# A change to a kernel

A Trainium2 kernel in Tile. Each change is traced through the code before it is run; then its result is given, and at the end why.

## The inputs

From the reference program:

~~~python
D_MODEL = 1024
BATCH = 1
SEQ = 256
DEPTH = 1
N_META = 16
DN_HEADS = 4
DN_HEAD_DIM = 128
DN_WIDTH = DN_HEADS * DN_HEAD_DIM
DN_CONV = 4
DN_CHUNK = 64
SB_HEADS = 8
SB_HEAD_DIM = 64
SB_WIDTH = SB_HEADS * SB_HEAD_DIM
SB_BLOCK = 128
N_BRANCH = 2
IN_COLS = 4 * DN_WIDTH + 2 * DN_HEADS + 3 * SB_WIDTH + N_BRANCH * D_MODEL
SPLIT_POINTS = [3 * DN_WIDTH, 4 * DN_WIDTH, 4 * DN_WIDTH + DN_HEADS, 4 * DN_WIDTH + 2 * DN_HEADS,
                4 * DN_WIDTH + 2 * DN_HEADS + 3 * SB_WIDTH]
COL_DN_V0 = 2 * DN_WIDTH
COL_SB_V0 = 4 * DN_WIDTH + 2 * DN_HEADS + 2 * SB_WIDTH
N_GROUPS = 4
EXPERTS_PER_GROUP = 8
TOP_K_IN_GROUP = 2
EXPERT_FF = 256
DEEPNORM_ALPHA = (2.0 * DEPTH) ** 0.25
DEEPNORM_BETA = (8.0 * DEPTH) ** -0.25
LN_EPS = 1e-5
RMS_EPS = 1e-6
DEPTH_2 = 2
N_MIXERS = 3
N_HEADS = 8
HEAD_DIM = D_MODEL // N_HEADS
ROT_DIM = HEAD_DIM // 4
ROPE_THETA = 500000.0
MOBA_BLOCK = 256
MOBA_TOPK = 3
Q_CHUNK = 16
POOL_WINDOWS = (2, 4, 8, 16)
CONV_WIDTH = 3
def setup_inputs(seed=0):
    out = dict(first_inputs(seed))
    for name, value in second_inputs(seed + 1).items():
        if name != "x":
            out[name + "_2"] = value
    return out
def setup_inputs(seed=0):
    import zlib
    import numpy as np
    out = dict(_drawn_inputs(seed))
    spreads = {}
    factors = {'b_gate': 8.0,
     'dn_norm_g': 7.009,
     'router_group_b': 8.0,
     'router_expert_b': 8.0,
     'norm_mix_2': 4.647,
     'norm_final_2': 22.976,
     'norm_mlp_2': 7.479,
     'pool_scale_2': 8.0}
    for name, (base, spread) in spreads.items():
        noise = np.random.default_rng([zlib.crc32(name.encode()), seed]).standard_normal(out[name].shape)
        drawn = base * np.exp(spread * noise) if base else spread * noise
        out[name] = __import__('jax').numpy.asarray(drawn.astype(out[name].dtype))
    for name, factor in factors.items():
        out[name] = (out[name] * factor).astype(out[name].dtype)
    return out
~~~

## The kernel

This version passes the check below. Parts that the changes do not touch are left out, as marked.

~~~python
from contextlib import ExitStack, nullcontext
import numpy as np
import concourse.bass as bass
import concourse.tile as tile
from concourse import mybir
from concourse.bass import ds
from concourse._compat import with_exitstack
F32 = mybir.dt.float32
F32R = mybir.dt.float32r
I32 = mybir.dt.int32
AF = mybir.ActivationFunctionType
OP = mybir.AluOpType
AX = mybir.AxisListType
PSUM = bass.MemoryType.PSUM
D = 1024
SEQ = 256
META = 16
T = META + SEQ
H = 4
SBH = 8
NG = 8
CAP = 32
LATE = 8
RS_AT = 6
FILL_SPEC = "0123"
N_STICKS = 2
G_PRE = ()
FRONT = 2
SPARE_AT = 3
ROT_AT = 5
# ... lines 31 to 37 stand in the diff
N_LAST2 = 4
N_RING = 5
N_RING2 = 6
# ... lines 41 to 50 stand in the diff
BIG = 1e30
WINDOWS = (2, 4, 8, 16)
def _consts():
    p = np.arange(128)
    i = p[None, :]
    j = p[:, None]
    parts = {}
    parts["ident"] = np.eye(128)
    parts["ones"] = np.ones((128, 128))
    parts["strict"] = np.where(i > j, 1.0, 0.0)
    tri = np.where(i <= j, 0.0, NEG)
    parts["iota"] = np.broadcast_to(np.arange(32.0) - 1000.0, (128, 32))
    parts["rev4"] = np.broadcast_to(4.0 - np.arange(4.0), (128, 4))
    parts["eid"] = np.broadcast_to(np.concatenate([np.arange(32) // 4, np.arange(32) % 4]).astype(float), (128, 64))
    fr = np.float32(500000.0) ** (-np.arange(0, 32, 2, dtype=np.float32) / np.float32(32.0))
    parts["freq"] = np.broadcast_to(fr[None].astype(np.float32), (128, 16))
    parts["nincl"] = np.where(i >= j, 0.0, NEG)
    for s in (1, 2, 4, 8, 16, 32, 64):
        same = (i // (2 * s)) == (j // (2 * s))
# ... lines 70 to 110 left out
def _fill_order():
# ... lines 112 to 115 left out
    for c in FILL_SPEC:
        o += sb[int(c)] if c in "0123" else [zs.pop(0)] if c == "z" else [g.pop(0)]
# ... lines 118 to 123 left out
STILL = [False] * 24 + [True] * 8 + [u for u in UP for _ in range(2)] + [True] * 2 + [u for u in UP for _ in range(2)]
SHIFT = 24
_VCOLS = {}
# ... lines 127 to 135 left out
def _rows():
    o = 0
    for n, w in (("ln_emb_g", D), ("ln_emb_b", D), ("ln1_g", D), ("ln1_b", D), ("ln2_g", D), ("ln2_b", D),
                 ("norm_final", D), ("dn_norm_g", 128), ("rb", 36)):
# ... lines 140 to 143 left out
def host_arrays(inp):
# ... lines 145 to 200 left out
    def mlp(up, down):
        u = pair(wst(up), 2).reshape(8, 2, 128, 2048)
        d = down.reshape(8, 2, 2, 128, 1024).transpose(0, 1, 3, 2, 4).reshape(8, 2, 128, 2048)
# ... lines 204 to 215 left out
def tile_hybrid_block(ctx: ExitStack, tc: tile.TileContext, A, out, dump=None, stop=99):
    nc = tc.nc
    V, S, G, PE = nc.vector, nc.scalar, nc.gpsimd, nc.tensor
# ... lines 219 to 221 left out
    ring = ctx.enter_context(tc.tile_pool(name="ring", bufs=N_RING))
# ... lines 223 to 225 left out
    act1 = ctx.enter_context(tc.tile_pool(name="act1", bufs=1))
# ... lines 227 to 231 left out
    def C(n, p=slice(0, 128)):
        o, w = _COFF[n]
        return cst[p, o:o + w] if o < _NPERM else cpre[p, o - _NPERM:o - _NPERM + w]
    def col(n, i):
        o, _ = _VCOLS[n]
        return colv[:, o + i:o + i + 1]
    def row(n, pool, tag="row"):
        o, w = _ROWS[n]
        t = pool if tag is None else pool.tile([128, w], F32, tag=tag, name="row_" + n)
# ... lines 241 to 247 left out
    def split_into(hi, lo, src, sub=None, after=(None, None)):
        with tc.issue_after(after[0].ins) if after[0] else nullcontext():
            S.copy(hi, src)
        with tc.issue_after(after[1].ins) if after[1] else nullcontext():
            (sub or V).tensor_tensor(lo, src, hi.bitcast(F32), op=OP.subtract)
    class Stream:
# ... lines 254 to 257 left out
        def load(self, n):
            while self.got < min(n, self.n):
                self.raw.append(load_chunk(self.dram, self.got))
                self.got += 1
        def split(self):
            i, q = divmod(self.i, 2)
            self.i += 1
            if q == 0:
                self.load(i + N_RING)
                self.cur = self.raw.pop(0)
            s = slice(q * 1024, q * 1024 + 1024)
# ... lines 269 to 276 left out
            split_into(wh, wl, self.cur[:, s], G if self.i - 1 in self.g_halves else V, self.after)
            self.q.append((wh, wl))
        def ahead(self):
            while self.i < 2 * self.n and len(self.q) < self.depth:
                self.split()
        def half(self):
            self.ahead()
            return self.q.pop(0)
# ... lines 285 to 294 left out
    def ws_front(stream, ms, xh, xl, width, fn, newbank):
        ws = [stream.half() for _ in ms]
        ps_ = [newbank() for _ in ms]
        for k in range(8):
            o = slice(k * 128, k * 128 + 128)
            for (wh, wl), p in zip(ws, ps_):
                PE.matmul(p[:, :width], wh[:, o], xh[:, k, :], start=k == 0, stop=False)
                PE.matmul(p[:, :width], wl[:, o], xh[:, k, :], start=False, stop=False)
        for m, (wh, wl), p in zip(ms, ws, ps_):
            for k in range(8):
                o = slice(k * 128, k * 128 + 128)
                PE.matmul(p[:, :width], wh[:, o], xl[:, k, :], start=False, stop=k == 7)
            fn(m, p)
    def xs_half(stream, k0, nk, xh, xl, banks, t0=0):
        wh, wl = stream.half()
        for k in (k0, k0 + 1):
            w1 = wh[:, (k - k0) * 512:(k - k0 + 1) * 512]
            w2 = wl[:, (k - k0) * 512:(k - k0 + 1) * 512]
            for c in range(2):
                tsl = slice(t0 + c * 128, t0 + c * 128 + 128)
# ... lines 315 to 317 left out
    def xs_front(stream, n, nk, xh, xl, banks):
        ws = [stream.half() for _ in range(n)]
        for part in range(2):
            for i, k in [(k // 2, k) for k in range(2 * n)]:
                w = ws[i][part][:, k % 2 * 512:k % 2 * 512 + 512]
                for x_ in (xh,) if part else (xh, xl):
                    for c in range(2):
                        PE.matmul(banks[c], x_[:, k, c * 128:c * 128 + 128], w, start=k == 0 and not part and x_ is xh,
                                  stop=part == 1 and k == nk - 1)
# ... lines 327 to 334 left out
        V.tensor_scalar(ti, x.bitcast(I32), 1, None, op0=OP.arith_shift_right)
        V.tensor_scalar(y.bitcast(I32), ti, -1.0, float(0x5F1FFFF9), op0=OP.mult, op1=OP.add)
        V.tensor_tensor(t, y, y, op=OP.mult)
        V.tensor_tensor(t, t, x, op=OP.mult)
        V.scalar_tensor_tensor(z, t, -RS_A, y, op0=OP.add, op1=OP.mult)
        V.tensor_tensor(t, z, z, op=OP.mult)
        V.tensor_tensor(t, t, x, op=OP.mult)
        V.tensor_scalar(y, t, RS_Q[0], RS_Q[1], op0=OP.mult, op1=OP.add)
        V.tensor_tensor(y, y, t, op=OP.mult)
        V.scalar_tensor_tensor(y, y, RS_Q[2], z, op0=OP.add, op1=OP.mult)
# ... lines 345 to 349 left out
        V.tensor_scalar(ti, x.bitcast(I32), 1, None, op0=OP.arith_shift_right)
        V.tensor_scalar(y.bitcast(I32), ti, -1.0, float(0x5F1FFFF9), op0=OP.mult, op1=OP.add)
        V.scalar_tensor_tensor(t, y, x, y, op0=OP.mult, op1=OP.mult)
        V.scalar_tensor_tensor(z, t, -RS_A, y, op0=OP.add, op1=OP.mult)
        V.scalar_tensor_tensor(t, z, x, z, op0=OP.mult, op1=OP.mult)
        V.tensor_scalar(y, t, RS_Q[0], RS_Q[1], op0=OP.mult, op1=OP.add)
        V.tensor_tensor(y, y, t, op=OP.mult)
        V.scalar_tensor_tensor(y, y, RS_Q[2], z, op0=OP.add, op1=OP.mult)
        return y
    def moments(mv, s):
        s = s if isinstance(s, list) else [s[:, 0:512], s[:, 512:1024]]
# ... lines 361 to 371 left out
    def rescale(dst, src, mu, r, by_s):
        if not by_s:
            return V.tensor_scalar(dst, src, mu, r, op0=OP.subtract, op1=OP.mult)
        else:
            nm = small.tile([128, 1], F32, tag="nm", name="nm")[:dst.shape[0]]
            V.scalar_tensor_tensor(nm, mu, -1.0, r, op0=OP.mult, op1=OP.mult)
            return S.activation(dst, src, AF.Identity, bias=nm, scale=r)
    v3 = lambda t: t.rearrange("p (h d) -> p h d", d=128)
    HS = [slice(h * 128, (h + 1) * 128) for h in range(4)]
    h0 = act1.tile([128, 2, D], F32, tag="rowsA", name="h0")
    px = ctx.enter_context(ExitStack())
    pre = px.enter_context(tc.tile_pool(name="pre", bufs=1))
    ps = ctx.enter_context(tc.tile_pool(name="ps", bufs=8, space=PSUM))
    mixx = px.enter_context(ExitStack())
    mix = mixx.enter_context(tc.tile_pool(name="mix", bufs=1, side="right"))
    def bank(name="bank"):
        return ps.tile([128, 512], F32, tag="bank", name=name)
    def warm(n):
        p = bank()
        for _ in range(n):
            PE.matmul(p[:, :128], ident, ident, start=True, stop=True)
    hh = pre.tile([128, 8, T], F32R, tag="hh", name="hh")
    hl = pre.tile([128, 8, T], F32R, tag="hl", name="hl")
# ... lines 395 to 420 left out
    ident = C("ident")
# ... lines 422 to 432 left out
    wpre.after = (None, front)
    wpre.split()
    wpre.after = (None, None)
    pk = [bank("pk") for _ in range(4)]
    pm = bank("pk")
# ... lines 438 to 482 left out
        V.scalar_tensor_tensor(cv(m), cv(m), 1.0, ac, op0=OP.add, op1=OP.mult)
# ... lines 484 to 511 left out
        V.tensor_tensor(w3(XT), bc("ident"), w3(t0), op=OP.subtract)
# ... lines 513 to 545 left out
    def delta():
# ... lines 547 to 576 left out
        rk = rsqrt(ssk, (128, 12))
# ... lines 578 to 676 left out
        PE.transpose(p[:, 0:128], mk, ident)
        PE.transpose(p[:, 128:256], mv_, ident)
        S.copy(mrow, p[:, :256].rearrange("p (a d) -> p a d", d=128))
        XTs = [None] * 3
        live = [0, 1, 2]
        while live:
            for i in list(live):
                r = next(gens[i])
                if r is not None:
# ... lines 686 to 693 left out
        V.tensor_tensor(v3(vb), vd[:, None, :].to_broadcast([128, 4, 128]),
                        C("hmask")[:, :, None].to_broadcast([128, 4, 128]), op=OP.mult)
# ... lines 696 to 750 left out
        ofin.append(oraw)
    ofin = []
    def stick(j, sb):
        vrow = v_of[j % 2].rearrange("p (a d) -> p a d", d=128)
        p = bank()
        for i, (a, b) in enumerate(CH):
            PE.transpose(p[:b - a, HS[i]], sb[:, 2, a:b], ident)
        zz_ = [bank(), bank()]
        hps = [slice(0, 64), slice(64, 128)]
# ... lines 760 to 764 left out
        for h in range(2):
            V.scalar_tensor_tensor(zs[:, h, :], zz_[h][:, :416], 0.125, C("sbmask"), op0=OP.mult, op1=OP.add)
        S.activation(e, zs, AF.Abs)
        S.activation(e, e, AF.Exp, scale=-1.0)
        S.activation(e, e, AF.Ln, bias=1.0)
        yield
        V.scalar_tensor_tensor(e, zs, 0.0, e, op0=OP.max, op1=OP.add)
# ... lines 772 to 775 left out
        G.tensor_tensor(zs, zs, e, op=OP.subtract)
# ... lines 777 to 780 left out
        for h in range(2):
            pt = bank()
            for i, a in enumerate((16, 160, 288)):
                PE.transpose(pt[:, HS[i]], zs[:, h, a:a + 128], ident)
            for i, a in enumerate((0, 144)):
                PE.transpose(pt0[:16, h * 256 + i * 128:h * 256 + i * 128 + 128], zs[:, h, a:a + 16], ident)
# ... lines 787 to 798 left out
    def gate(m):
        ws_half(wpre, m, 8, hh[:, :, META:], hl[:, :, META:], SEQ,
                lambda m_, p: S.activation(gT(m_), p[:, :SEQ], AF.Tanh, bias=col("bgate", m_), scale=0.5), bank)
    def sb_evac(m, p):
        V.scalar_tensor_tensor(gT(8 + m), gT(8 + m), 1.0, p[:, :SEQ], op0=OP.add, op1=OP.mult)
    def fill():
        sb = None
        pz2 = [None, None]
        for kind, m in FILL:
            if kind == "sb":
# ... lines 809 to 811 left out
                ws_half(wpre, m, 8, hh[:, :, o:], hl[:, :, o:], T - o, lambda m_, p: S.copy(sb[:, m_ % 3, o:], p[:, :T - o]),
                        bank)
                if m % 3 == 2:
                    sticks.append(stick(m // 3, sb))
            elif kind == "z":
                if m == 0:
                    pz2 = [bank(), bank()]
                xs_half(wpre, 2 * m, 8, hh, hl, pz2, META)
                if m == 3:
                    for c in range(2):
                        zt = mix.tile([128, 512], F32, tag="zt", name="zt")
                        S.activation(zt, pz2[c], AF.Tanh, scale=0.5)
                        V.scalar_tensor_tensor(zr[:, c, :], zt, 1.0, pz2[c], op0=OP.add, op1=OP.mult)
                        G.tensor_tensor(v3(zr[:, c, :]), v3(zr[:, c, :]), gdn[:, None, :].to_broadcast([128, 4, 128]),
# ... lines 826 to 829 left out
    def router_weights():
        t = mix.tile([128, 2, 288], F32, tag="zt", name="wr2")
        k36 = lambda a: a.rearrange("p (k n) -> p k n", n=36)
        for q, n in enumerate(("ln1g", "ln1b")):
            o = _VCOLS[n][0]
            V.tensor_tensor(k36(t[:, q, :]), k36(wrt), colv[:, o:o + 8, None].to_broadcast([128, 8, 36]), op=OP.mult)
            p = bank()
            PE.matmul(p[:, :288], C("ones"), t[:, q, :], start=True, stop=True)
            V.tensor_reduce(rcb[:, q, :], p[:, :288].rearrange("p (k n) -> p n k", n=36), axis=AX.X, op=OP.add)
        V.tensor_scalar(rcb[:, 0, :], rcb[:, 0, :], 1.0 / D, None, op0=OP.mult)
        V.tensor_tensor(rcb[:, 1, :], rcb[:, 1, :], rb, op=OP.add)
        V.tensor_tensor(k36(wrt), k36(t[:, 0, :]), rcb[:, None, 0, :].to_broadcast([128, 8, 36]), op=OP.subtract)
    exq = []
    exn, sn = [0], [0]
    ring2, ring3 = [[[None] for _ in range(n)] for n in (N_RING2, N_RING3)]
# ... lines 845 to 847 left out
    def slot():
        j = sn[0] % n_slots
        sn[0] += 1
        pool, tag = places[j]
        return (pool[0] if isinstance(pool, list) else pool).tile([128, 2048], F32, tag=tag, name="wexp")
    def prefetch(n):
        while exn[0] < 99 and len(exq) < n and sn[0] - n_slots < (exq[0][0] if exq else sn[0]):
            if ring3[0][0] is None and sn[0] >= 4 + N_RING2:
# ... lines 856 to 858 left out
            num, t = sn[0], slot()
            with tc.issue_after(last_load[0].ins) if last_load[0] else nullcontext():
                if 0 <= i - 12 * SPARE_AT < 3:
                    last_load[0] = spare_load[0](t, i - 12 * SPARE_AT)
                else:
                    g, k = divmod(i if i < 12 * SPARE_AT else i - 3, 12)
                    last_load[0] = nc.sync.dma_start(t, A["wexp"][g, k].rearrange("p e n -> p (e n)"))
            exq.append((num, t))
    last_load, spare_load = [None], [None]
# ... lines 868 to 870 left out
    ws_front(wpre, DN_ORDER[:FRONT], hh, hl, T, dn_evac, bank)
    for n, m in enumerate(DN_ORDER):
        if n >= FRONT:
            ws_half(wpre, m, 8, hh, hl, T, dn_evac, bank)
        if n == 1:
            ab_columns()
        for _ in range(DN_STEPS.count(n)):
# ... lines 878 to 885 left out
    while m_on or f_on or sticks:
        if it == 2:
            router_weights()
        if it >= 8:
            with tc.issue_after(mark["DVE"].ins):
# ... lines 891 to 900 left out
    for c in range(2):
        V.tensor_tensor(oraw[:, c, :], oraw[:, c, :], zr[:, c, :], op=OP.mult)
        p = bank()
        for h in range(4):
            PE.transpose(p[:, HS[h]], oraw[:, c, HS[h]], ident)
# ... lines 906 to 919 left out
    ml = pre.tile([128, 8, SEQ], F32R, tag="hl", name="ml")
    def dn_merge(m, p):
        V.scalar_tensor_tensor(gT(m), gT(m), 1.0, p[:, :SEQ], op0=OP.add, op1=OP.mult)
        G.tensor_tensor(gT(m), gT(m), gT(8 + m), op=OP.add)
        S.activation(mh[:, m, :], gT(m), AF.Copy, scale=0.5)
# ... lines 925 to 933 left out
    def mixed(c):
        for n in range(2):
            sl = (slice(None), c, slice(n * 512, n * 512 + 512))
            V.scalar_tensor_tensor(h0[sl], h0[sl], ALPHA, pw[n][c], op0=OP.mult, op1=OP.add)
    px.close()
    bank2 = bank4 = bank
    def accs():
        return [[bank("acc") for _ in range(2)] for _ in range(2)]
# ... lines 942 to 948 left out
    def affine(i, dst, src, g, b):
        if i % 2:
            V.tensor_scalar(dst, src, g, b, op0=OP.mult, op1=OP.add)
        else:
            S.activation(dst, src, AF.Identity, bias=b, scale=g)
    mx = ctx.enter_context(ExitStack())
    moe = mx.enter_context(tc.tile_pool(name="moe", bufs=1, reuse_waits="tile"))
    for i in range(N_RING3):
        ring3[i][0] = mx.enter_context(tc.tile_pool(name=f"ring3_{i}", bufs=1, reuse_waits="tile"))
    hT = ring.tile([128, 2, 8, 128], F32, tag="w", name="hT")
    L = moe.tile([128, 2, 36], F32, tag="t2", name="L")
    for c in range(2):
        mixed(c)
        for kq in range(2):
            p = bank()
            for k in range(4):
                PE.transpose(p[:, HS[k]], h0[:, c, (kq * 4 + k) * 128:(kq * 4 + k + 1) * 128], ident)
            S.copy(hT[:, c, kq * 4:kq * 4 + 4, :], v3(p))
    st1 = [ln_stats(h0[:, c, :]) for c in range(2)]
    for c in range(2):
        pl = bank()
        for k in range(8):
            PE.matmul(pl[:, :36], hT[:, c, k, :], wrt[:, k * 36:(k + 1) * 36], start=k == 0, stop=k == 7)
        V.scalar_tensor_tensor(L[:, c, :], pl[:, :36], st1[c][1], rcb[:, 1, :], op0=OP.mult, op1=OP.add)
    warm(WARM)
    for c in range(2):
        rescale(h0[:, c, :], h0[:, c, :], *st1[c], True)
    def rt(shape, name, dt=F32, **kw):
        return moe.tile([128] + shape, dt, name=name, **kw)
    def tt(o, a, b, op):
        V.tensor_tensor(o, a, b, op=op)
# ... lines 980 to 982 left out
    tt(gd, L[:, :, 0:4], gm.to_broadcast([128, 2, 4]), OP.subtract)
    goh = rt([2, 4], "goh")
    V.scalar_tensor_tensor(goh, gd, -(2.0 ** -25), C("rev4")[:, None, :].to_broadcast([128, 2, 4]),
                           op0=OP.is_ge, op1=OP.mult)
    gm2 = rt([2, 1], "gm2")
    V.tensor_reduce(gm2, goh, axis=AX.X, op=OP.max)
# ... lines 989 to 991 left out
    tt(sel, L[:, :, 4:36].rearrange("p c (g e) -> p c g e", e=8), goh[:, :, :, None].to_broadcast([128, 2, 4, 8]), OP.add)
    top = rt([2, 8], "top")
    tix = rt([2, 8], "tix", mybir.dt.uint32)
    for c in range(2):
        V.max(top[:, c, :], sel[:, c].rearrange("p g e -> p (g e)"))
    for c in range(2):
        V.max_index(tix[:, c, :], top[:, c, :], sel[:, c].rearrange("p g e -> p (g e)"))
    tf = rt([2, 2, 1], "tf")
    V.tensor_scalar(tf[:, :, :, 0], tix[:, :, 0:2], -1000.0, None, op0=OP.add)
    oh = rt([2, 2, 32], "oh", tag="ysh")
    for c in range(2):
        tt(oh[:, c], C("iota")[:, None, :].to_broadcast([128, 2, 32]), tf[:, c].to_broadcast([128, 2, 32]), OP.is_equal)
    msk = rt([2, 32], "msk")
    tt(msk, oh[:, :, 0, :], oh[:, :, 1, :], OP.add)
    msk_ = msk.rearrange("p c e -> p (c e)")
    pr = bank4()
    PE.matmul(pr[:, 0:64], C("strict"), msk_, start=True, stop=False)
    PE.matmul(pr[:, 32:64], C("ones"), msk_[:, 0:32], start=False, stop=True)
# ... lines 1010 to 1018 stand in the diff
    S.activation(ge_, gd, AF.Exp)
    gs = rt([2, 1], "gs")
    V.tensor_reduce(gs, ge_, axis=AX.X, op=OP.add)
    w2 = rt([2, 2, 1], "w2")
    tt(w2[:, :, 1, :], top[:, :, 1:2], top[:, :, 0:1], OP.subtract)
    S.activation(w2[:, :, 1, :], w2[:, :, 1, :], AF.Exp)
    wd = rt([2, 1], "wd")
    V.scalar_tensor_tensor(wd, w2[:, :, 1, :], 1.0, gs, op0=OP.add, op1=OP.mult)
    V.reciprocal(w2[:, :, 0, :], wd)
    tt(w2[:, :, 1, :], w2[:, :, 1, :], w2[:, :, 0, :], OP.mult)
    for c in range(2):
        tt(oh[:, c], oh[:, c], w2[:, c].to_broadcast([128, 2, 32]), OP.mult)
    cmb = rt([2, 32], "cmb")
    tt(cmb, oh[:, :, 0, :], oh[:, :, 1, :], OP.add)
    ci = rt([32], "ci")
    cx = rt([32], "cx")
    ctr = rt([1], "ctr")
    n_ext = moe.tile([1, 1], I32, name="n_ext")
    def count_blocks():
# ... lines 1038 to 1040 left out
        PE.matmul(pc_[:, 0:32], C("ones"), msk_[:, 0:32], start=True, stop=False)
        PE.matmul(pc_[:, 0:32], C("ones"), msk_[:, 32:64], start=False, stop=True)
        V.tensor_copy(cnt, pc_[:, 0:32])
        V.tensor_scalar(nb, cnt, float(CAP), None, op0=OP.is_gt)
        for m_ in range(2, SEQ // CAP):
            V.scalar_tensor_tensor(nb, cnt, float(CAP * m_), nb, op0=OP.is_gt, op1=OP.add)
        V.tensor_tensor_scan(ci, nb, nb, 0.0, op0=OP.add, op1=OP.bypass)
        tt(cx, ci, nb, OP.subtract)
        V.tensor_scalar(n_ext, ci[0:1, 31:32], -1.0, 0.0, op0=OP.add, op1=OP.max)
        V.memset(ctr, 0.0)
    prefetch(n_slots)
    def gather(g, Gt):
        xt = moe.tile([128, 8, 128], F32, tag="xt", name="xt")
        def part(k0, k1):
            p = bank2()
            for k in range(k0, k1):
                for c in range(2):
                    PE.matmul(p[:, (k - k0) * 128:(k - k0 + 1) * 128], h0[:, c, k * 128:(k + 1) * 128], Gt[:, c, :],
                              start=c == 0, stop=c == 1)
            for k in range(k0, k1):
                affine(k, xt[:, k, :], p[:, (k - k0) * 128:(k - k0 + 1) * 128], col("ln1g", k), col("ln1b", k))
        return xt, part
    xt, part0 = gather(0, G0)
    gathered = list(zip((0,) + PARTS, PARTS))
    part0(*gathered.pop(0))
    ya = None
    pos_i = moe.tile([128, 2], I32, name="pos_i")
    nc.sync.dma_start(pos_i, A["pos"])
    trig = perm.tile([128, 2, 2, 16], F32, name="trig")
    def rotation():
        pos = moe.tile([128, 2], F32, name="pos")
        V.tensor_copy(pos, pos_i)
        ang = moe.tile([128, 2, 2, 16], F32, tag="t1", name="ang")
        for c in range(2):
            V.tensor_scalar(ang[:, 0, c, :], C("freq"), pos[:, c:c + 1], None, op0=OP.mult)
        TWO_PI = 2.0 * np.pi
        parts_, rest = [], TWO_PI
        for bits in (8, 8, 8):
            e_ = np.floor(np.log2(rest))
            q_ = np.floor(rest / 2.0 ** (e_ - bits + 1)) * 2.0 ** (e_ - bits + 1)
            parts_.append(float(q_))
            rest -= q_
        parts_.append(float(np.float32(rest)))
        a0 = ang[:, 0].rearrange("p c f -> p (c f)")
        a1 = ang[:, 1].rearrange("p c f -> p (c f)")
        ki = moe.tile([128, 32], I32, tag="xjk", name="ki")
        kf = moe.tile([128, 32], F32, tag="xact", name="kf")
# ... lines 1088 to 1094 left out
        V.tensor_tensor(a1, a1, kf, op=OP.add)
# ... lines 1096 to 1103 left out
    def who_is_next():
        act = rt([32], "xact", tag="xact")
        V.tensor_scalar(act, cx, ctr, None, op0=OP.is_le)
        V.scalar_tensor_tensor(act, ci, ctr, act, op0=OP.is_gt, op1=OP.mult)
        off = rt([32], "xoff", tag="xoff")
        V.tensor_scalar(off, cx, ctr, float(CAP), op0=OP.subtract, op1=OP.mult)
        V.tensor_scalar(off, off, float(-CAP), None, op0=OP.add)
        jk = rt([32], "xjk", tag="xjk")
        who = rt([2], "xwho")
        for q in range(2):
            V.scalar_tensor_tensor(jk, act, 1.0, C("eid")[:, q * 32:(q + 1) * 32], op0=OP.mult, op1=OP.mult,
                                   accum_out=who[:, q:q + 1])
        whoi = moe.tile([1, 2], I32, name="xwhoi")
        V.tensor_copy(whoi, who[0:1, :])
        return act, off, whoi
    def where(whoi):
        eg = nc.values_load(whoi[0:1, 0:1], engines=[mybir.EngineType.SP], min_val=0, max_val=7)
        ej = nc.values_load(whoi[0:1, 1:2], engines=[mybir.EngineType.SP], min_val=0, max_val=3)
# ... lines 1122 to 1125 left out
    def spare_tokens(act, off):
        gx = rt([2, CAP], "xG", tag="t0")
        gxc = rt([2, CAP], "xGc", tag="t1")
# ... lines 1129 to 1131 left out
        for c in range(2):
            tt(sv[:, c, :], rk[:, c, :], off, OP.add)
            V.scalar_tensor_tensor(jk, act, 1.0, sv[:, c, :], op0=OP.mult, op1=OP.mult, accum_out=s1[:, c, 0:1])
            V.scalar_tensor_tensor(jk, act, 1.0, cmb[:, c, :], op0=OP.mult, op1=OP.mult, accum_out=s1[:, c, 1:2])
            V.tensor_scalar(gx[:, c, :], C("iota"), s1[:, c, 0:1], None, op0=OP.is_equal)
            V.tensor_scalar(gxc[:, c, :], gx[:, c, :], s1[:, c, 1:2], None, op0=OP.mult)
        px_ = bank2()
        for k in range(8):
            for c in range(2):
                PE.matmul(px_[:, k * CAP:(k + 1) * CAP], h0[:, c, k * 128:(k + 1) * 128], gx[:, c, :],
                          start=c == 0, stop=c == 1)
        xx = rt([8, CAP], "xx")
        V.tensor_tensor(xx, px_[:, :8 * CAP].rearrange("p (k s) -> p k s", s=CAP),
                        colv[:, lg:lg + 8, None].to_broadcast([128, 8, CAP]), op=OP.mult)
        V.tensor_tensor(xx, xx, colv[:, lb:lb + 8, None].to_broadcast([128, 8, CAP]), op=OP.add)
        pp = bank2()
        for c in range(2):
            PE.transpose(pp[:CAP, c * 128:(c + 1) * 128], gxc[:, c, :], ident)
# ... lines 1150 to 1156 stand in the diff
                w = weights(k // 2)
            PE.matmul(pg[:CAP, :], xx[:, k, :], w[:, (k % 2) * 512:(k % 2 + 1) * 512], start=k == 0, stop=k == 7)
        hid = moe.tile([128, 256], F32, tag="hid", name="xhid")[:CAP]
        S.activation(hid, pg[:CAP, :256], AF.Silu)
        V.tensor_tensor(hid, hid, pg[:CAP, 256:], op=OP.mult)
        pt = bank2()
        for q in range(2):
            PE.transpose(pt[:, q * CAP:(q + 1) * CAP], hid[:, q * 128:(q + 1) * 128], ident[:CAP, :CAP])
# ... lines 1165 to 1171 stand in the diff
                PE.matmul(py[:CAP, :], hT[:, q, :], w[:, q * 512:(q + 1) * 512], start=q == 0, stop=q == 1)
            S.copy(ys, py[:CAP, :])
            for c in range(2):
                PE.matmul(ya[c][n], pm[:, c * 128:(c + 1) * 128], ys, start=False, stop=False)
        V.tensor_scalar(ctr, ctr, 1.0, None, op0=OP.add)
    def overflow(wx):
        act, off, whoi = who_is_next()
        eg, ej = where(whoi)
        xx, pm = spare_tokens(act, off)
        def weights(i):
# ... lines 1182 to 1188 stand in the diff
            with tc.issue_after(last_load[0].ins):
                place.extend(where(first[2]))
        return spare_weights(t, *place, 4 * j, 4)
    spare_load[0] = load_spare
    def places_of(Gc):
        pP = bank2()
        for c in range(2):
            PE.transpose(pP[:, c * 128:(c + 1) * 128], Gc[:, c, :], ident)
        Pm = moe.tile([128, SEQ], F32R, tag="Pm", name="Pm")
        V.tensor_scalar(Pm, pP[:, :SEQ], 0.0, None, op0=OP.is_gt)
        pw_ = moe.tile([128, 1], F32, tag="pwt", name="pwt", bufs=2)
        V.tensor_reduce(pw_, pP[:, :SEQ], axis=AX.X, op=OP.add)
        return Pm, pw_
    def weighted(parts_, Pw):
        yh = moe.tile([128, 512], F32R, tag="ysh", name="ysh")
        yl = moe.tile([128, 512], F32R, tag="ysl", name="ysl")
        for sl, p in parts_:
            mark["ACT"] = S.activation(yh[:, sl], p, AF.Copy, scale=Pw)
        for sl, p in parts_:
            V.scalar_tensor_tensor(yl[:, sl], p, Pw, yh[:, sl].bitcast(F32), op0=OP.mult, op1=OP.subtract)
        return yh, yl
    def scatter(g, n, Pm, ys):
        for c in range(2):
            for i in range(2):
                added[0] = PE.matmul(ya[c][n], Pm[:, c * 128:(c + 1) * 128], ys[i], start=g == 0 and i == 0,
# ... lines 1214 to 1228 stand in the diff
            rotation()
        if g == SPARE_AT - 1:
            spare = spare_tokens(*first[:2])
        if g == SPARE_AT:
            flush()
            wsp = [exq.pop(0)[1] for _ in range(3)]
            spare_block(*spare, lambda i: wsp[i // 2][:, (i % 2) * 1024:(i % 2 + 1) * 1024])
# ... lines 1236 to 1261 stand in the diff
                    Gt = one_hot(g + 1)
        hid = moe.tile([128, 256], F32, tag="hid", name="hid")
        S.activation(hid, pg[:, :256], AF.Silu)
        V.tensor_tensor(hid, hid, pg[:, 256:], op=OP.mult)
# ... lines 1266 to 1272 stand in the diff
        hT = moe.tile([128, 2, 128], F32, tag="hT", name="hT")
        evac(hT, pt[:, :256].rearrange("p (q s) -> p q s", s=128))
        full, hf = slice(0, 512), (slice(0, 256), slice(256, 512))
        py = bank2()
        for i in range(2):
            down(py, full, hT, chunk(), i)
            prefetch(n_slots)
        pend.append((g, 0, Pm, weighted([(full, py)], Pw)))
        if g < NG - 1:
# ... lines 1282 to 1307 stand in the diff
                    for k in range(4):
                        PE.matmul(p[:, HS[k]], colv[:, o + 4 * q + k:o + 4 * q + k + 1].to_broadcast([128, 128]), ident,
                                  start=True, stop=True)
                    for c in range(2):
                        hs_ = slice(q * 512, (q + 1) * 512)
                        V.scalar_tensor_tensor(res[:, c, hs_], p, ALPHA, (h0 if op == OP.mult else res)[:, c, hs_],
                                               op0=OP.mult, op1=op)
    with tc.issue_after(added[0].ins):
        warm(WARM3)
    mv2 = small.tile([128, 2, 2], F32, tag="mv2", name="mv2", bufs=1)
    for c in range(2):
        moments(mv2[:, c, :], ya[c])
    V.tensor_scalar(mv2[:, :, 1], mv2[:, :, 1], 1e-5, None, op0=OP.add)
    r2 = rsqrt(mv2[:, :, 1], (128, 2))
    nm = small.tile([128, 1], F32, tag="nm", name="nm")
    V.scalar_tensor_tensor(nm, mv2[:, 0, 0:1], -1.0, r2[:, 0:1], op0=OP.mult, op1=OP.mult)
    for n in range(2):
        ns = slice(n * 512, n * 512 + 512)
        S.activation(h0[:, 0, ns], ya[0][n], AF.Identity, bias=nm, scale=r2[:, 0:1])
        rows2 = V.tensor_scalar(h0[:, 1, ns], ya[1][n], mv2[:, 1, 0:1], r2[:, 1:2], op0=OP.subtract, op1=OP.mult)
# ... lines 1328 to 1330 left out
    cvp.append(ctx.enter_context(tc.tile_pool(name="cvt2", bufs=2, reuse_waits="tile")))
    wpost = Stream(A["wpost"], 81, still=STILL)
    wpost.load(N_RING)
    def scaled(x, k, gname, xh, xl):
        S.activation(xh[:, k, :], x[:, k, :], AF.Copy, scale=col(gname, k))
# ... lines 1336 to 1341 left out
    pk = [bank() for _ in range(4)]
    for k, c in [(k, c) for k in range(8) for c in range(2)]:
        PE.transpose(pk[k // 2][:, (k % 2) * 256 + c * 128:(k % 2) * 256 + c * 128 + 128],
                     h0[:, c, k * 128:(k + 1) * 128], ident)
    pk = [pk[k // 2][:, (k % 2) * 256:(k % 2 + 1) * 256] for k in range(8)]
    for k in range(8):
        x3 = S.activation(xh[:, k, :], pk[k], AF.Identity, bias=gb2[:, 1, k:k + 1], scale=gb2[:, 0, k:k + 1])
# ... lines 1349 to 1356 left out
    wpost.after = (None, None)
# ... lines 1358 to 1360 left out
    def mean_square(x, m, acc):
        sq = post.tile([128, 2, SEQ], F32, tag="sq", name="sq", bufs=2)
        S.activation(sq, x[:, m - 1:m + 1, :], AF.Square)
        if not acc:
            acc.append(sq)
        elif m < 7:
            t = post.tile([128, 2, SEQ], F32, tag="acc", name="acc", bufs=2)
            G.tensor_tensor(t, acc[0], sq, op=OP.add)
            acc[0] = t
        else:
            acc.append(sq)
    def total(acc):
        t = post.tile([128, 2, SEQ], F32, tag="acc", name="acc", bufs=2)
        G.tensor_tensor(t, acc[0], acc[1], op=OP.add)
        t1 = post.tile([128, SEQ], F32, tag="acc1", name="acc1")
        G.tensor_tensor(t1, t[:, 0, :], t[:, 1, :], op=OP.add)
        return t1
    def rstd(s):
        t = small.tile([128, 2], F32, tag="ms", name="ms")
        V.tensor_scalar(t, s, 1.0 / D, 1e-6, op0=OP.mult, op1=OP.add)
        return [rsqrt1(t[:, c:c + 1]) for c in range(2)]
    def rstd_columns(acc):
        t = total(acc)
        p = bank()
        for c in range(2):
            PE.matmul(p[:, c:c + 1], t[:, c * 128:(c + 1) * 128], C("ones")[:, 0:1], start=True, stop=True)
        return rstd(p[:, :2])
    def to_rows():
        t = early.tile([128, 2048], F32, tag="w3", name="rows").rearrange("p (c d) -> p c d", d=D)
        for c in range(2):
            for n in range(2):
                p = bank()
                for k in range(4):
                    PE.transpose(p[:, HS[k]], x[:, n * 4 + k, c * 128:(c + 1) * 128], ident)
# ... lines 1395 to 1397 left out
    at = atx.enter_context(tc.tile_pool(name="at", bufs=1, reuse_waits="tile"))
    qkv_ = [early.tile([128, 2048], F32, tag=f"w{i}", name="qkv") for i in range(3)]
    qkT = [t.rearrange("p (h t) -> p h t", t=SEQ) for t in qkv_[:2]]
    vv = qkv_[2].rearrange("p (c d) -> p c d", d=D)
# ... lines 1402 to 1407 left out
    def rope_rows(n, pb):
        out_ = []
        for c in range(2):
            r = at.tile([128, 4, 128], F32, tag="qrow", name="qrow", bufs=4)
            S.activation(r.rearrange("p h d -> p (h d)"), pb[c], AF.Copy, scale=rs[c])
            sn = trig[:, 0, c, None, :].to_broadcast([128, 4, 16])
            cs = trig[:, 1, c, None, :].to_broadcast([128, 4, 16])
# ... lines 1415 to 1420 left out
            out_.append(r)
        def go():
            for c in range(2):
                p = bank4()
                for h in range(4):
                    PE.transpose(p[:, HS[h]], out_[c][:, h, :], ident)
                hf = n // 2
                evac(qkT[n % 2][:, hf * 4:hf * 4 + 4, c * 128:(c + 1) * 128], p.rearrange("p (h t) -> p h t", t=128))
        return go
    scs = {}
    def scores(h):
# ... lines 1432 to 1440 left out
        S.activation(sc[:, 0:128], sc[:, 0:128], AF.Exp, bias=mx_[:, 0:1], scale=SC, accum_out=mx_[:, 2:3])
        S.activation(sc[:, 128:384], sc[:, 128:384], AF.Exp, bias=mx_[:, 1:2], scale=SC, accum_out=mx_[:, 3:4])
# ... lines 1443 to 1447 left out
    def probs(h):
        p = bank4()
        for i_ in range(3):
            PE.transpose(p[:, HS[i_]], scs[h][:, HS[i_]], ident)
        pts[h] = at.tile([128, 384], F32, tag="pT", name="pT", bufs=3)
        evac(pts[h], p[:, :384])
    def values(h):
        hs_ = slice(h * 128, h * 128 + 128)
# ... lines 1456 to 1460 left out
    for t in HEADS.split():
        if t.isdigit():
            step = at_step[int(t[0]), int(t[1])] = []
        else:
            step.append(({"s": scores, "p": probs, "v": values}[t[0]], int(t[1])))
# ... lines 1466 to 1472 left out
    for n in range(6):
# ... lines 1474 to 1486 left out
        if n < 4:
            later.append(rope_rows(n, pb))
        else:
            for c in range(2):
                S.activation(vv[:, c, (n - 4) * 512:(n - 3) * 512], pb[c], AF.Copy, scale=rs[c])
# ... lines 1492 to 1508 left out
    def mlp(xh, xl, acc, n_last, after):
        ac = [[bank4("acc") for _ in range(2)] for _ in range(2)]
# ... lines 1511 to 1524 left out
        def down(g, k, w, c, n):
            hh_, hl_ = [t[:, k, c * 128:(c + 1) * 128] for t in hb[g]]
            wh, wl = [t[:, n * 512:(n + 1) * 512] for t in w]
            PE.matmul(ac[c][n], hh_, wh, start=g == 0 and k == 0, stop=False)
            PE.matmul(ac[c][n], hh_, wl, start=False, stop=False)
            PE.matmul(ac[c][n], hl_, wh, start=False, stop=g == 7 and k == 3)
        def scale():
            p = bank2()
            for c in range(2):
                PE.matmul(p[:, c:c + 1], sums[:, c * 128:(c + 1) * 128], C("ones")[:, 0:1], start=True, stop=True)
            V.tensor_scalar(r2, p[:, :2], 1.0 / D, 1e-6, op0=OP.mult, op1=OP.add)
# ... lines 1536 to 1539 left out
        for g in range(8):
            if g < 7:
                up(g + 1)
            if g == 0:
                scale()
# ... lines 1545 to 1547 left out
            while k < 4:
                n_k = n_last if g == 7 and k + n_last == 4 else 1
                ws = [wpost.half() for _ in range(n_k)]
                for c, n in quarters:
                    for j in range(n_k):
                        down(g, k + j, ws[j], c, n)
# ... lines 1554 to 1559 left out
    def square_sum(c, n, o, ss):
        sq = post.tile([128, 512], F32, tag="sq", name="sqr", bufs=2)
        S.activation(sq, o, AF.Square, scale=D ** -0.5, accum_out=ss[:, c, n:n + 1])
# ... lines 1563 to 1573 left out
    def last(c, n, o):
        square_sum(c, n, o, ss)
        if n:
            r = rstd_rows(c, ss)
            if c:
                S.activation(pmat[:, :, 144:], pmat[:, :, 144:], AF.Copy, scale=r)
# ... lines 1580 to 1582 left out
    xt, pp = [bank2() for _ in range(4)], []
    def transposed(c):
        for k in range(8):
            o = k % 2 * 256 + c * 128
            PE.transpose(xt[k // 2][:, o:o + 128], rows[:, c, k * 128:(k + 1) * 128], ident)
# ... lines 1588 to 1598 left out
    for k in range(4):
        S.copy(x[:, 2 * k:2 * k + 2, :].rearrange("p k t -> p (k t)"), xt[k])
    for g in range(4):
        pp.append(bank2())
    windows(0)
    windows(1)
    for kk in range(8):
        p = pp[kk // 2][:, kk % 2 * 256:kk % 2 * 256 + 256]
        S.activation(ph[:, kk, :], p, AF.Copy, scale=col("nmix1", kk))
# ... lines 1608 to 1610 left out
    for q in range(2):
        wh, wl = wpost.half()
        for j in range(4):
            m = 4 * q + j
            p = bank4()
            for k in range(2):
                ws_ = slice((j * 2 + k) * 128, (j * 2 + k + 1) * 128)
                kk = m // 2 * 2 + k
                PE.matmul(p[:, :SEQ], wh[:, ws_], ph[:, kk, :], start=k == 0, stop=False)
                PE.matmul(p[:, :SEQ], wl[:, ws_], ph[:, kk, :], start=False, stop=False)
                PE.matmul(p[:, :SEQ], wh[:, ws_], plo[:, kk, :], start=False, stop=k == 1)
# ... lines 1622 to 1630 left out
    of = fin.tile([128, 2, D], F32, name="of")
    def last(c, n, o):
        square_sum(c, n, o, ss)
        G.tensor_tensor(of[:, c, n * 512:(n + 1) * 512], o, nf[:, n * 512:(n + 1) * 512], op=OP.mult)
# ... lines 1635 to 1658 left out
~~~

## The check

Each version is built for the chip and then run in the instruction-level simulator with its race detector on. The run must end, and the outputs must be finite and agree with the reference within bounds. A version can fail by a data race, a semaphore race, a deadlock, NaN or inf, wrong values, a read of memory that it has not written, or a refusal by the build. The simulator fills memory that was never written with NaN and refuses most reads of bytes that still belong to an earlier tile. Tile gives a tile its slot at its first write; tiles of one tag take their slots in the order in which the code first writes them, while other ready work may be reordered; a deadlock over slots is found when the kernel is built. The race detector takes semaphore waits and drains, with what follows from them, as order. Queue order serves between TensorE's matmuls and transposes, except in the row-tile case below; on another engine it does not order a compute instruction's write after an earlier compute instruction's read, whatever the distance. It also counts as data races, when nothing orders them, two engines on one PSUM bank and 32-partition quadrant, reads included; two matmuls from different row tiles of one tiling mode into one bank and quadrant; and two Pool instructions in which different Q7 cores both read or both write the same 16 partitions, the cores being counted from each operand's start partition. A wait on an engine's compute instruction covers its earlier compute instructions. Most reads of SBUF or PSUM bytes last written under another tensor's name are refused, padding included.

## Change 1, to the kernel above

~~~diff
--- before.py
+++ after.py
@@ -31,7 +31,6 @@
 HEADS = "32 s0 36 s1 42 s2 p0 44 s3 p1 46 s4 50 s5 p2 52 v0 p3 s6 54 s7 v1 p4 56 v2 p5 60 v3 p6 p7 v4 v5 v6 v7"
 WARM0 = 10
 WARM = 14
-WARM2 = 8
 WARM3 = 16
 PAD = 32
 N_LAST1 = 2
@@ -41,10 +40,11 @@
 N_RING3 = 5
 EXTRA = (2, 5, 8, 11)
 DEPTH = 3
-PARTS = (4, 6, 8)
+PARTS = (1, 2, 4, 6, 8)
+LOOP_AT = 6
+G_ELSE = (1, 4, 6)
 BS_AT = (0, 1, 1)
 COUNT_AT = 0
-CHUNKS = (0, 2)
 DN_STEPS = (3, 5, 10, 10, 11, 11)
 ALPHA = float(np.float32(2.0 ** 0.25))
 NEG = -1e30
@@ -1010,9 +1010,12 @@
     rk = rt([2, 32], "rk")
     V.scalar_tensor_tensor(rk.rearrange("p c e -> p (c e)"), msk_, -1000.0, pr[:, :64], op0=OP.mult, op1=OP.add)
     def one_hot(g):
-        t = moe.tile([128, 2, 128], F32, tag="G", name="G")
-        tt(t.rearrange("p c (e j) -> p c e j", j=CAP), C("iota")[:, None, None, :].to_broadcast([128, 2, 4, CAP]),
-           rk[:, :, g * 4:(g + 1) * 4, None].to_broadcast([128, 2, 4, CAP]), OP.is_equal)
+        t = moe.tile([128, 2, 128], F32, tag="xx" if g in G_ELSE else "G", name="G")
+        for c in range(2) if g == 0 else (slice(None),):
+            n = 1 if g == 0 else 2
+            o, a = (t[:, c:c + 1], rk[:, c:c + 1]) if g == 0 else (t, rk)
+            tt(o.rearrange("p c (e j) -> p c e j", j=CAP), C("iota")[:, None, None, :].to_broadcast([128, n, 4, CAP]),
+               a[:, :, g * 4:(g + 1) * 4, None].to_broadcast([128, n, 4, CAP]), OP.is_equal)
         return t
     G0 = one_hot(0)
     ge_ = rt([2, 4], "ge")
@@ -1150,7 +1153,7 @@
         pm = moe.tile([CAP, SEQ], F32, name="xpm")
         V.tensor_copy(pm, pp[:CAP, :SEQ])
         return xx, pm
-    def spare_block(xx, pm, weights, loop=False):
+    def spare_block(xx, pm, weights):
         pg = bank2()
         for k in range(8):
             if k % 2 == 0:
@@ -1165,7 +1168,7 @@
         hT = rt([2, CAP], "xhT")
         S.copy(hT.rearrange("p q s -> p (q s)"), pt[:, :2 * CAP])
         for n in range(2):
-            ys = moe.tile([128, 512], F32, tag="xt" if loop else "ys" + "hl"[n], name="xys")[:CAP]
+            ys = moe.tile([128, 512], F32, tag="ys" + "hl"[n], name="xys")[:CAP]
             w = weights(4 + n)
             py = bank2()
             for q in range(2):
@@ -1182,7 +1185,7 @@
             t = wx[:, i % 2 * 1024:i % 2 * 1024 + 1024]
             spare_weights(t, eg, ej, 2 * i, 2)
             return t
-        spare_block(xx, pm, weights, True)
+        spare_block(xx, pm, weights)
     first, place = [], []
     def load_spare(t, j):
         if not place:
@@ -1214,15 +1217,16 @@
                                      stop=g == NG - 1 and i == 1)
     def flush():
         for a in pend:
-            scatter(*a)
+            with tc.issue_after(behind[0]):
+                scatter(*a)
         pend.clear()
     def down(py, sl, hT, w, i, c0=0):
         for e in range(4):
-            PE.matmul(py[32 * e:32 * e + 32, :sl.stop - sl.start], hT[:, i, 32 * e:32 * e + 32], w[:, e, sl],
-                      start=i == 0, stop=i == 1)
+            behind[0] = PE.matmul(py[32 * e:32 * e + 32, :sl.stop - sl.start], hT[:, i, 32 * e:32 * e + 32], w[:, e, sl],
+                                  start=i == 0, stop=i == 1).ins
     def chunk():
         return exq.pop(0)[1].rearrange("p (e n) -> p e n", n=512)
-    pend, added = [], [None]
+    pend, added, behind = [], [None], [None]
     Gt = G0
     for g in range(NG):
         if g == ROT_AT:
@@ -1236,26 +1240,37 @@
             prefetch(n_slots)
         pg = bank2()
         for k in range(8):
-            if g == 0 and k in CHUNKS:
-                part0(*gathered.pop(0))
+            if g == 0:
+                while gathered and gathered[0][0] <= k + 1:
+                    with tc.issue_after(behind[0]) if k else nullcontext():
+                        part0(*gathered.pop(0))
+            if g == NG - 1 and k == LOOP_AT:
+                wx = slot()
+                with tc.issue_after(last_load[0].ins):
+                    n_x = nc.values_load(n_ext[0:1, 0:1], min_val=0, max_val=14)
+                with tc.For_i(0, n_x, 1):
+                    overflow(wx)
             w = chunk()
             for e in range(4):
-                PE.matmul(pg[32 * e:32 * e + 32, :], xt[:, k, 32 * e:32 * e + 32], w[:, e, :], start=k == 0, stop=k == 7)
+                behind[0] = PE.matmul(pg[32 * e:32 * e + 32, :], xt[:, k, 32 * e:32 * e + 32], w[:, e, :],
+                                      start=k == 0, stop=k == 7).ins
             if g == 0 and k == COUNT_AT:
                 count_blocks()
                 first.extend(who_is_next())
             prefetch(n_slots)
+            if k == 1:
+                if ya is None:
+                    ya = accs()
+                flush()
             if k == 4:
                 gc = Gt.rearrange("p c (e j) -> p c e j", j=CAP)
                 tt(gc, gc, cmb[:, :, g * 4:(g + 1) * 4, None].to_broadcast([128, 2, 4, CAP]),
                    OP.mult)
-                if ya is None:
-                    ya = accs()
-                flush()
-                if g == NG - 1:
-                    for c in range(2):
-                        for n in range(2):
-                            PE.matmul(ya[c][n], ident, res[:, c, n * 512:(n + 1) * 512], start=False, stop=False)
+                if g == NG - 2:
+                    with tc.issue_after(behind[0]):
+                        for c in range(2):
+                            for n in range(2):
+                                PE.matmul(ya[c][n], ident, res[:, c, n * 512:(n + 1) * 512], start=False, stop=False)
             if k == 5:
                 Pm, Pw = places_of(Gt)
                 if g + 1 < NG:
@@ -1266,7 +1281,8 @@
         if g + 1 < NG:
             xt, part = gather(g + 1, Gt)
             part(0, 4)
-            part(4, 8)
+            with tc.issue_after(behind[0]):
+                part(4, 8)
         pt = bank2()
         for i in range(2):
             PE.transpose(pt[:, i * 128:(i + 1) * 128], hid[:, i * 128:(i + 1) * 128], ident)
@@ -1282,26 +1298,26 @@
             py = bank2()
             for i in range(2):
                 down(py, full, hT, chunk(), i)
+                if g == NG - 3 and i:
+                    res = slot().rearrange("p (c d) -> p c d", d=D)
                 prefetch(n_slots)
             flush()
             pend.append((g, 1, Pm, weighted([(full, py)], Pw)))
         else:
-            warm(WARM2)
-            wx = slot()
-            with tc.issue_after(last_load[0].ins):
-                n_x = nc.values_load(n_ext[0:1, 0:1], min_val=0, max_val=14)
-            with tc.For_i(0, n_x, 1):
-                overflow(wx)
             py = [bank2()[:, :256], bank2()[:, :256]]
+            ws_ = [chunk() for _ in range(2)]
             for i in range(2):
-                w = chunk()
                 for q in range(2):
-                    down(py[q], hf[q], hT, w, i)
+                    down(py[q], hf[q], hT, ws_[i], i)
             flush()
-            pend.append((g, 1, Pm, weighted(list(zip(hf, py)), Pw)))
-            flush()
-        if g == NG - 2:
-            res = slot().rearrange("p (c d) -> p c d", d=D)
+            ys = moe.tile([128, 512], F32, tag="xt", name="ysf")
+            S.activation(ys[:, :256], py[0], AF.Copy, scale=Pw)
+            V.tensor_scalar(ys[:, 256:], py[1], Pw, None, op0=OP.mult)
+            for c in range(2):
+                for q in range(2):
+                    added[0] = PE.matmul(ya[c][1][:, hf[q]], Pm[:, c * 128:(c + 1) * 128].bitcast(F32), ys[:, hf[q]],
+                                         start=False, stop=True)
+        if g == NG - 3:
             for o, op in ((lg, OP.mult), (lb, OP.add)):
                 for q in range(2):
                     p = bank2()
~~~

### Trace

1. Hunks in order.
 - Constants: WARM2 and CHUNKS go; PARTS becomes (1, 2, 4, 6, 8); LOOP_AT = 6 and G_ELSE = (1, 4, 6) are new.
 - `one_hot`: tag "xx" for g in G_ELSE, otherwise "G"; g = 0 is written in two pieces.
 - `spare_block`: `loop` goes; xys always takes tags "ysh"/"ysl".
 - `flush`, `down`: `behind[0]` records a TensorE instruction, and scatters are issued after it.
 - Main loop: the parts of group 0's gather are spread over k; the overflow loop moves to g = 7, k = 6; the flush moves to k = 1; the residual matmuls move to g = 6.
 - `part(4, 8)` is issued after `behind[0]`.
 - Tail: `res` takes its slot in g = 5; the last scatter becomes plain F32 matmuls with `ys` under tag "xt".

2. `one_hot` for g = 0: `t[:, c:c + 1]` is [128, 1, 128], rearranged to [128, 1, 4, 32]. The iota broadcast with n = 1 and `a[:, :, 0:4, None]` have that shape too. Together the two pieces fill the tile. Closed.

3. Do the tags "xx" and "G" overlap in life? G1 ("xx") is written at g = 0, k = 5 and last read by `places_of(Gt)` at g = 1, k = 5. The spare xx is written at g = 2 and read by `spare_block` at the start of g = 3. G4 is written at g = 3, k = 5 and last read at g = 4, k = 5; G6 runs from g = 5 to g = 6, k = 5. The loop's xx comes at g = 7, k = 6. Each [2, 128] F32 tile is 1024 bytes, as is [8, 32]. The even groups and G7 use "G" in G0, G2, G3, G5, G7 order, and each predecessor ends at its own k = 5 in `places_of`. No cycle appears.

4. Group 0's gather. `gathered = list(zip((0,) + PARTS, PARTS))` gives (0,1), (1,2), (2,4), (4,6), (6,8); zip stops at the fifth. (0,1) runs before the loop. The condition is `gathered[0][0] <= k + 1`.
 - k = 0: 1 <= 1, so (1,2) runs; 2 <= 1 is false.
 - k = 1: 2 <= 2, so (2,4) runs.
 - k = 2: 4 <= 3 is false.
 - k = 3: 4 <= 4, so (4,6) runs.
 - k = 4: 6 <= 5 is false.
 - k = 5: 6 <= 6, so (6,8) runs.
 Every `xt[:, k, :]` is written in code before the matmul of that k, so no unwritten read arises on that side.

5. Is the other operand of those parts still what it was? `part` multiplies h0 by `Gt[:, c, :]`, where Gt is G0, the 0/1 selection. At k = 4 of every g, g = 0 included, the code runs `gc = Gt.rearrange("p c (e j) -> p c e j", j=CAP)` and `tt(gc, gc, cmb[:, :, g * 4:(g + 1) * 4, None]...)`. `gc` is a view of G0, so the multiplication is in place. Gt is replaced only at k = 5, by `Gt = one_hot(g + 1)`, and `part` keeps its own reference to G0 anyway.
 In code order, part (6,8) comes at the head of k = 5, after the k = 4 multiplication. Tile tracks the write and the later read, so the read waits for it: no race, but scaled contents. The replaced code ran the last part at k = 2 (`CHUNKS = (0, 2)`, parts (4,6) and (6,8)), before the multiplication.
 So for g = 0, p holds cmb · h0 instead of h0 for k = 6 and 7, and `affine` makes xt[:, 6:8] = gain · (weight · x) + bias. cmb is a combine weight built from `V.reciprocal(w2[:, :, 0, :], wd)` with wd = (1 + exp) · gs. Both factors are at least 1, so the weights are at most 1 and for the usual token well below it.

6. Consequence: features 768 to 1023 of every token sent to experts 0 to 3 enter the up projection shrunk. Both halves of pg take contributions from k = 6 and 7, and Silu and the product follow, so hid is wrong for those rows. The result is weighted again by Pw and added into ya. All values stay finite. `places_of` itself is right, since it reads G0 scaled once.

7. The moved loop at g = 7, k = 6. `pg` is open with k = 0 to 5 accumulated and holds one bank; ya holds four; three remain for px_, pp, pg, pt, py of the overflow, each released after its copy. Pairs such as pg and pt, or pt and py, fit in three. The ysh/ysl tiles of (6, 1) were consumed by the flush at k = 1, so xys may take them. xt of g = 7 is still needed, and xys no longer uses its tag. Closed by `flush()` at k == 1.

8. Slots. `res = slot()` in g = 5 follows the last `down` of chunk 74. The prefetch before it was bounded by `sn[0] - n_slots < exq[0][0]` with 74 at the head, so sn is at most 74 + n_slots, and the slot taken belonged to chunk 74 or an earlier one, whose readers are already in the code. `wx` comes as number 100 once all 99 loads are queued; its predecessor, 100 − n_slots, is consumed for any n_slots above about 7. The exact n_slots is in left-out lines. Nothing printed gives a cycle.

9. Residual: `res` is written at the end of g = 5 and read at g = 6, k = 4 with start=False. The ya groups were opened by scatter at g = 0 with start, so the bits are set and the matmul adds, as the Trainium skill's PSUM page states for matmuls without first_mm.

10. Tail: `ys` under "xt" is 2048 bytes against xt's 4096, written after the k = 7 matmuls that last read xt. Each half of ys is written by ScalarE or VectorE from its own bank of py. Pm is bitcast to F32 and holds 0 or 1, so the plain matmul selects exactly. (7, 0) is flushed before it. `added[0]` is set for the later `issue_after`. `behind[0]` is set by the k = 0 matmuls before its first use, since k = 0 takes `nullcontext()`.

11. Weighing: the build, the slots and the orders close on the printed lines. The fault of step 5 holds on every schedule, because the dependency fixes the multiplication before the read. It touches a quarter of the features for four experts of 32, so every token routed there gets a wrong mixture, which the later norms and second layer spread. The forecast is finite outputs beyond the bounds; a pass would require the bounds to absorb that error, which is unlikely.

Verdict before the run: it gives wrong values (chance of passing: 4 in 100).

### Result

The version deadlocked.

~~~text
DeadlockException: Deadlock detected!
Tile row_norm_final_7608 (needed by I-7609, InstDMACopy from kernel.py::242) is waiting for a slot of tag 'rowsA' of pool 'act1' (bufs=1); all of that tag's slots are held by h0_78.
Tile bank_4440 (needed by I-4381, BassTileLoopBlock from kernel.py::1251) is waiting for a slot of tag 'bank' (without tag= or offset=, a tile's tag is its name) of pool 'ps' (bufs=8); only 5 of that tag's slots are held (by acc_3247, acc_3248, acc_3249, acc_3250, bank_4329), but this control-flow block can't start until as many are free as its body uses.
Tile wraw_4683 (needed by I-4684, InstDMACopy from kernel.py::246) is waiting for a slot of tag 'w' of pool 'ring' (bufs=5); all of that tag's slots are held by wraw_4626, wraw_4628, wraw_4630, wraw_4632, wraw_4634.
If the tiles on a line above must be live at the same time, raise bufs= for their tag or give some of them another tag.
  line 1671, in kernel: with tile.TileContext(nc) as tc:
~~~

## Why change 1 failed

Another version passed the same check. Against the failing version:

~~~diff
--- before.py
+++ after.py
@@ -1159,7 +1159,7 @@
             if k % 2 == 0:
                 w = weights(k // 2)
             PE.matmul(pg[:CAP, :], xx[:, k, :], w[:, (k % 2) * 512:(k % 2 + 1) * 512], start=k == 0, stop=k == 7)
-        hid = moe.tile([128, 256], F32, tag="hid", name="xhid")[:CAP]
+        hid = moe.tile([128, 256], F32, tag="hT", name="xhid")[:CAP]
         S.activation(hid, pg[:CAP, :256], AF.Silu)
         V.tensor_tensor(hid, hid, pg[:CAP, 256:], op=OP.mult)
         pt = bank2()
@@ -1241,7 +1241,7 @@
         pg = bank2()
         for k in range(8):
             if g == 0:
-                while gathered and gathered[0][0] <= k + 1:
+                while gathered and gathered[0][0] <= 2 * k + 1:
                     with tc.issue_after(behind[0]) if k else nullcontext():
                         part0(*gathered.pop(0))
             if g == NG - 1 and k == LOOP_AT:
@@ -1316,7 +1316,7 @@
             for c in range(2):
                 for q in range(2):
                     added[0] = PE.matmul(ya[c][1][:, hf[q]], Pm[:, c * 128:(c + 1) * 128].bitcast(F32), ys[:, hf[q]],
-                                         start=False, stop=True)
+                                         start=False, stop=q == 1)
         if g == NG - 3:
             for o, op in ((lg, OP.mult), (lb, OP.add)):
                 for q in range(2):
~~~

The loop block waits for PSUM banks that cannot come free before it. The message counts 5 of 8 `bank` slots held: four `acc` tiles and `bank_4329`. Three are free, and it refuses the block because its body uses more.

`bank_4329` is likely `pg` of g = 7, opened by the k = 0 to 5 matmuls, since the change moved the loop to `k == LOOP_AT`. Its bank comes free only after `S.activation(hid, pg[:, :256], AF.Silu)` and the product. That `hid` has tag "hid", and in code order the body's `tag="hid", name="xhid"` precedes it. By the settled rule on first writes within a tag, the outer `hid` waits for the loop, `pg` for `hid`, and the loop for `pg`'s bank. The `wraw` and `row_norm_final` lines look like consequences.

The repair gives `xhid` tag "hT". The last two k steps and the outer `hid` can then precede the block, leaving four banks free. The passing build shows that four suffice. This removes the cycle; it is no silencing. Before the change the loop stood after `hid` and the g = 7 evacuations of `pg`, `pt` and the first `py`, where `pg` was already free.

The first-write rule is the check's; the block rule is the message's.

On a chip. The build stops while the instructions are being ordered, so no program exists and nothing reaches a chip.

The trace in hindsight. Step 7 went wrong: "three remain for px_, pp, pg, pt, py of the overflow, each released after its copy". Its count of five held banks matches the message. It assumed that the body could reuse three banks one after another, though the block cannot start with only three free. It closed on `flush()`, which concerns ysh/ysl. No step followed tag "hid". The printed `tag="hid", name="xhid"` inside the moved loop, before the g = 7 `hid` that frees `pg`, shows that the fifth bank could not be returned first.

Steps 4 to 6 stand on the code, except that "every token" is too wide: G0 holds only the first `CAP` tokens of each expert, and later ones go through `spare_tokens`. Part (6,8) at k = 5 reads G0 after the in-place scaling. The deadlock hid that fault, so its values were not run. The passing version lacks it: with `2 * k + 1` the last part runs at k = 3. Step 11 ranked it first because the slots were taken as closed. Step 3 also misstates which groups use "G": with `G_ELSE = (1, 4, 6)` they are 0, 2, 3, 5 and 7, as its own order lists, and not "the even groups and G7"; its finding of no cycle on those two tags is not touched by this.

To carry over. When a control-flow block is moved between an accumulator's first write and its evacuation, count the banks still held against as many as its body uses, not only against what it needs at once. Then check whether the evacuation's destination shares a tag with a tile first written inside the block.
